# A change to a kernel

A Trainium2 kernel in Tile. Each change is traced through the code before it is run; then its result is given, and at the end why.

## The inputs

From the reference program:

~~~python
D_MODEL = 1024
BATCH = 1
SEQ = 256
DEPTH = 2
GRID_W = 64
CTX_LEN = 256
EPS = 1e-6
N_MOD = 6
ATTN_HEADS = 8
ATTN_KV_HEADS = 2
HEAD_DIM = 64
AXIS_DIM = HEAD_DIM // 2
ROPE_THETA = 10000.0
Q_BLOCK = 128
SSM_HEADS = 8
SSM_HEAD_DIM = 64
SSM_D_INNER = SSM_HEADS * SSM_HEAD_DIM
SSM_GROUPS = 2
SSM_STATE = 64
SSM_CONV_W = 3
SSM_CHUNK = 128
SSM_CONV_DIM = SSM_D_INNER + 2 * SSM_GROUPS * SSM_STATE
Q_DIM = ATTN_HEADS * HEAD_DIM
KV_DIM = ATTN_KV_HEADS * HEAD_DIM
IDX_K = Q_DIM
IDX_V = IDX_K + KV_DIM
IDX_Z = IDX_V + KV_DIM
IDX_XBC = IDX_Z + SSM_D_INNER
IDX_DT = IDX_XBC + SSM_CONV_DIM
IN_PROJ_DIM = IDX_DT + 2 * SSM_HEADS
MIX_OUT_DIM = Q_DIM + SSM_D_INNER
SC_CONV_W = 3
FFN_HIDDEN = -(-(8 * D_MODEL) // (3 * 256)) * 256
N_EVEN = (DEPTH + 1) // 2
N_ODD = DEPTH // 2
DEPTH_2 = 1
HG_HEADS = 4
HG_HEAD_DIM = 128
HG_WIDTH = HG_HEADS * HG_HEAD_DIM
DN_HEADS = 4
DN_HEAD_DIM = 128
DN_WIDTH = DN_HEADS * DN_HEAD_DIM
MIX_WIDTH = HG_WIDTH + DN_WIDTH
HG_CHUNK = 32
def setup_inputs(seed=0):
    out = dict(first_inputs(seed))
    for name, value in second_inputs(seed + 1).items():
        if name != "x":
            out[name + "_2"] = value
    return out
def setup_inputs(seed=0):
    import zlib
    import numpy as np
    out = dict(_drawn_inputs(seed))
    spreads = {}
    factors = {'ctx': 2.712,
     'hy_q_norm': 8.0,
     'hy_k_norm': 8.0,
     'hy_conv_b': 5.29,
     'hy_d_skip': 5.712,
     'hy_ssm_norm': 3.952,
     'ctx_2': 4.111,
     'c_ctx_2': 6.227,
     'norm1_w_2': 8.0,
     'norm2_w_2': 5.552,
     'hg_norm_w_2': 8.0,
     'dn_norm_w_2': 8.0,
     'b_group_2': 8.0,
     'b_expert_2': 53.019,
     'final_norm_w_2': 7.98}
    for name, (base, spread) in spreads.items():
        noise = np.random.default_rng([zlib.crc32(name.encode()), seed]).standard_normal(out[name].shape)
        drawn = base * np.exp(spread * noise) if base else spread * noise
        out[name] = jnp.asarray(drawn.astype(out[name].dtype))
    for name, factor in factors.items():
        out[name] = (out[name] * factor).astype(out[name].dtype)
    return out
~~~

## The kernel

This version passes the check below. Parts that the changes do not touch are left out, as marked.

~~~python
from contextlib import ExitStack, nullcontext
import numpy as np
import concourse.bass as bass
import concourse.tile as tile
from concourse import mybir
from concourse._compat import with_exitstack
F32 = mybir.dt.float32
F32R = mybir.dt.float32r
U32 = mybir.dt.uint32
I32 = mybir.dt.int32
AF = mybir.ActivationFunctionType
ALU = mybir.AluOpType
AX = mybir.AxisListType
PSUM = bass.MemoryType.PSUM
DRAM = bass.MemoryType.DRAM
P = 128
D = 1024
KT = D // P
# ... lines 19 to 41 left out
_SOFF, _SW = _offsets(_CST)
_SA = _SOFF["ui"][0]
# ... lines 44 to 52 left out
def _constants():
# ... lines 54 to 66 left out
    row, col = np.floor(tok / 64), tok % 64
# ... lines 68 to 85 left out
def _pack(inputs):
# ... lines 87 to 94 left out
    cols = {
# ... lines 96 to 101 left out
        "dtw": mat(a["hy_w_in"][0][:, 2048:]),
# ... lines 103 to 105 left out
        "rw": mat(np.concatenate([a["w_group_2"][0], a["w_expert_2"][0]], axis=1)),
        "abw": mat(a["w_in_2"][0][:, 4608:]),
    }
    out["cols"] = np.ascontiguousarray(np.concatenate([cols[n] for n, _ in _COLS], axis=1))
# ... lines 110 to 115 left out
    out["rows"] = np.ascontiguousarray(np.concatenate([rows[n].reshape(1, -1) for n, _ in _ROWS], axis=1))
    out["bias"] = np.ascontiguousarray(
        np.concatenate([a["ada_b"], a["b_mod_2"]], axis=0).reshape(3, 3, 4, 512))
    out["cst"] = _constants()
    return out
@with_exitstack
def tile_model(ctx: ExitStack, tc: tile.TileContext, aps: dict, out: bass.AP, dbg=None):
    nc = tc.nc
    stop = (dbg or {}).get("stop")
    cp = ctx.enter_context(tc.tile_pool(name="cp", bufs=1))
    ring = ctx.enter_context(tc.tile_pool(name="ring", bufs=1))
    sp = ctx.enter_context(tc.tile_pool(name="sp", bufs=2))
    dram = ctx.enter_context(tc.tile_pool(name="dram", bufs=1, space=DRAM))
    NRAW, NHL, NMW, NAHEAD = 3, 3, 14, 20
    MORE = ((64, 32), (96, 64), (160, 64), (224, 32))
    states = ctx.enter_context(ExitStack())
    stp = states.enter_context(tc.tile_pool(name="states", bufs=1, side="right"))
    cols_sb = stp.tile([P, _CW], F32, name="cols_sb")
    rows_sb = stp.tile([P, _RW], F32, name="rows_sb")
# ... lines 135 to 141 stand in the diff
        return cols_sb[:, o:o + w]
    def row(n):
        o, w = _ROFF[n]
        return rows_sb[:, o:o + w]
    def cs(n):
        o, w = _SOFF[n]
        return cst[0][:, o:o + w] if o < _SA else cst[1][:, o - _SA:o - _SA + w]
    ident, ones = cs("ident"), cs("ones")
    tagsel = ["A"]
    psum = {}
    pst = ctx.enter_context(ExitStack())
    def banks(**tags):
# ... lines 154 to 160 stand in the diff
    side = []
    rate = [1]
    def pool(name):
        return tc.tile_pool(name=name, bufs=1, side="right" if tagsel[0] == "F" else "left")
    def pump(n=1):
        for _ in range(n):
            if not side or tagsel[0] != "A":
                return
            tagsel[0] = "F"
            for _ in range(len(side)):
                g = side.pop(0)
                try:
                    r = next(g)
                    side.append(g)
                    if r != "idle":
                        break
                except StopIteration:
                    break
            tagsel[0] = "A"
    def drain():
        while side:
            pump()
    def mm(o, l, r, start=True, stop=True):
        return nc.tensor.matmul(o, l, r, start=start, stop=stop)
    def mm3(o, l, r, start, stop):
        mm(o, l[0], r[0], start, False)
        mm(o, l[0], r[1], False, False)
        mm(o, l[1], r[0], False, stop)
    def f32(a):
        return a.bitcast(F32)
    cidx = [0]
    def evict(o, i):
        cidx[0] += 1
        if cidx[0] % 2:
            nc.scalar.copy(o, i)
# ... lines 196 to 203 stand in the diff
        nc.sync.dma_start(v, src)
        return v
    def wsplit(raw, a, n):
        r = 1024 // n
        out = []
        for k0 in range(0, a, r):
            m = min(r, a - k0)
            hl = ring.tile([P, 2, 1024], F32R, tag="whl", name="whl", bufs=NHL)
            hi, lo = [hl[:, i, :m * n].rearrange("p (a n) -> p a n", a=m) for i in range(2)]
            split_to(hi, lo, raw[:, k0:k0 + m, :])
            out += [(hi[:, k, :], lo[:, k, :]) for k in range(m)]
        return out
    def wtile(src, a, n):
        r = wsplit(raw_tile(src, a, n), a, n)
        pump(rate[0])
# ... lines 219 to 223 left out
    def rsq(o, i, scale, eps, shape=None):
        nc.gpsimd.tensor_scalar(o, i, scale, eps, op0=ALU.mult, op1=ALU.add)
# ... lines 226 to 232 left out
    S = [stp.tile([P, 2, 4, P], F32, name=n) for n in ("Shg", "Sdn")]
    gvs = ctx.enter_context(ExitStack())
    gvp = gvs.enter_context(tc.tile_pool(name="gv", bufs=1, side="right"))
    csil = {}
    for s, (a, b) in (("1", ("c1", "c1c")), ("2", ("c2", "c2c"))):
        t = gvp.tile([P, KT, 32], F32, name="csil" + s)
        nc.gpsimd.memset(t, 0.0)
        nc.scalar.activation(t[:, :, 0], col(a), AF.Silu)
        nc.scalar.activation(t[:, :, 1], col(b), AF.Silu)
        csil[s] = t
    MATS = [(aps["ada_w"][0], "1"), (aps["ada_w"][1], "1"), (aps["w_mod_2"], "2")]
    def run(g):
        try:
            while True:
# ... lines 247 to 252 stand in the diff
        bs = gvp.tile([4, 512], F32, tag="gvb", name="gvb", bufs=1)
# ... lines 254 to 260 stand in the diff
        for g in range(4):
            mm(o[32 * g:32 * g + 32, :], cs("sel")[:4, g * 32:(g + 1) * 32], bs, False, True)
        r = gvp.tile([P, 512], F32, tag="gvr", name="gvr", bufs=1)
        nc.scalar.copy(r, o)
        return r
    def gv_cols(r, nr, name):
        t = bank()
        for j in range(4):
            nc.tensor.transpose(t[:, j * P:(j + 1) * P], r[:, j * P:(j + 1) * P], ident)
        v = t.rearrange("p (j g r) -> p r g j", j=4, g=4)
        outs = []
        for i in range(nr):
            c = cp.tile([P, 4, 4], F32, name=f"{name}_{i}")
            nc.vector.tensor_copy(c, v[:, i])
            outs.append(c.rearrange("p g j -> p (g j)"))
# ... lines 276 to 285 left out
    def need(k):
        while k not in MOD:
            pump()
# ... lines 289 to 302 left out
        nc.vector.scalar_tensor_tensor(a, sc, 1.0, nw, op0=ALU.add, op1=ALU.mult)
# ... lines 304 to 307 left out
        nc.scalar.activation(jk, x, AF.Square, accum_out=ss)
# ... lines 309 to 315 left out
        nc.scalar.activation(jk, x, AF.Square, accum_out=o)
# ... lines 317 to 321 left out
    def norm_steps(a, sh, hi, lo, src=None, xsplit=None):
        with pool("nrm") as np_:
# ... lines 324 to 336 left out
            for b in range(2):
                dg.append(np_.tile([P, P], F32, name=f"dg{b}"))
# ... lines 339 to 350 left out
            if xsplit is not None:
                for b in range(2):
                    n = np_.tile([P, D], F32, tag="xn", name="xn", bufs=2)
                    nc.scalar.activation(n, xs[b], AF.Copy, scale=rs[:, b:b + 1])
                    nc.vector.tensor_copy(xsplit[b][0], n)
                    nc.vector.tensor_sub(xsplit[b][1], n, f32(xsplit[b][0]))
    X = [cp.tile([P, D], F32, name=f"x{b}") for b in range(2)]
    for b in range(2):
        nc.gpsimd.dma_start(X[b], aps["x"][b * P:(b + 1) * P, :])
    def residual(b, n, o, g, tp):
        t = tp.tile([P, 512], F32, tag="rt", name="rt", bufs=2)
        nc.vector.tensor_mul(t, o, g[:, n * 512:(n + 1) * 512])
        x = X[b][:, n * 512:(n + 1) * 512]
        nc.vector.tensor_add(x, x, t)
        square_sum(SSQ[:, b, n:n + 1], x, t)
    def out_proj(w, lh, ll, gd, first=None, after=None):
        with tc.tile_pool(name="op", bufs=1) as op:
            g = bc_row(gd, op)
            for n in range(2):
                o = [bank() for _ in range(2)]
                for k0 in (0, 4):
                    wt = first(n) if first is not None and k0 == 0 else wtile(wsrc(w, k0, 4, n * 512, 512), 4, 512)
# ... lines 373 to 375 left out
                    for k, b in kb:
                        mm3(o[b], (lh[:, k0 + k, b * P:(b + 1) * P], ll[:, k0 + k, b * P:(b + 1) * P]),
                            wt[k], k0 + k == 0, k0 + k == KT - 1)
                    if n and not k0 and after is not None:
                        after(0, op)
                for b in range(2):
                    residual(b, n, o[b], g, op)
            if after is not None:
                after(1, op)
    def dump(name, ap):
        if dbg is not None and name in dbg:
            nc.gpsimd.dma_start(dbg[name], ap)
    def hybrid(begin):
        w = aps["hy_w_in"]
        with ExitStack() as stack:
            hp = stack.enter_context(tc.tile_pool(name="hy", bufs=1))
            proj = ExitStack()
            hh = proj.enter_context(tc.tile_pool(name="hyh", bufs=1))
            hi = hh.tile([P, KT, 512], F32R, name="h_hi")
            lo = hh.tile([P, KT, 512], F32R, name="h_lo")
            with tc.tile_pool(name="nrm0", bufs=1) as np_:
                xT = np_.tile([P, KT, 512], F32, name="xT")
                for s in range(2):
                    xn = []
                    for b in range(2):
                        n = np_.tile([P, D], F32, tag="xn", name="xn", bufs=4)
                        x = X[b]
                        if s:
                            x = n
                            nc.gpsimd.dma_start(x, aps["ctx"][b * P:(b + 1) * P, :])
                        rs = rstd_of(x, np_)
                        nc.vector.tensor_scalar(n, x, rs, None, op0=ALU.mult)
                        xn.append(n)
                    for k in range(0, KT, 2):
                        t = bank()
                        for j in range(2):
                            for b in range(2):
# ... lines 413 to 426 stand in the diff
            xbc = [sd.tile([P, 512], F32, name=f"xbc{f}") for f in range(6)]
            def conv(f, o):
                cw = col("hcw").rearrange("p (f j) -> p f j", f=6)
                t = hs.tile([P, 512], F32, tag="rp", name="cv", bufs=3)
                nc.scalar.activation(t, o, AF.Identity, bias=col("hcb")[:, f:f + 1], scale=cw[:, f, 1:2])
                t2 = t.rearrange("p (s t) -> p s t", s=2)
                o2 = o.rearrange("p (s t) -> p s t", s=2)
                nc.vector.scalar_tensor_tensor(t2[:, :, 1:], o2[:, :, :255], cw[:, f, 0:1], t2[:, :, 1:],
                                               op0=ALU.mult, op1=ALU.add)
# ... lines 436 to 450 stand in the diff
                for k0 in range(0, KT, nk):
                    wt = wtile(wsrc(w, k0, nk, 1280 + f0 * P, nf * P), nk, nf * P)
                    for k in range(nk):
                        kk = k0 + k
# ... lines 455 to 460 stand in the diff
            rope_s = hp.tile([P, 2, 2, 64], F32, name="rope_s")
            for i, n in enumerate(("qn", "kn")):
                g = row(n)
                for b in range(2):
                    nc.gpsimd.tensor_mul(rope_c[:, i, b, :], cs("cos")[:, b * 64:(b + 1) * 64], g)
                    s = cs("sin")[:, b * 64:(b + 1) * 64]
                    nc.gpsimd.tensor_mul(rope_s[:, i, b, 0::2], s[:, 0::2], g[:, 1::2])
                    nc.gpsimd.tensor_mul(rope_s[:, i, b, 1::2], s[:, 1::2], g[:, 0::2])
            gy = hp.tile([P, 4, 256], F32, name="gy")
            side.append(ssd(sd, xbc, dtT, gy))
            def rope(x, nh, i, b, dst):
                c = rope_c[:, i, b, :].unsqueeze(1).to_broadcast([P, nh, 64])
                s = rope_s[:, i, b, :].unsqueeze(1).to_broadcast([P, nh, 64])
                t = hs.tile([P, 512], F32, tag="rp", name="rp", bufs=3)
                t = t[:, :nh * 64].rearrange("p (h d) -> p h d", h=nh)
                nc.vector.tensor_mul(dst, x, c)
                nc.vector.tensor_mul(t[:, :, 0::2], x[:, :, 1::2], s[:, :, 0::2])
                nc.vector.tensor_mul(t[:, :, 1::2], x[:, :, 0::2], s[:, :, 1::2])
                nc.vector.tensor_add(dst, dst, t)
            v_sb = hp.tile([P, 4, P], F32, name="v_sb")
            kd = [hp.tile([P, 512], F32, name=f"kd{j}") for j in range(2)]
            pump(2)
            wt = wtile(wsrc(w, 0, 8, 512, 256), 8, 256)
            kvo = [bank() for _ in range(2)]
            for k in range(KT):
                for b in range(4):
                    mm3(kvo[b // 2][:, (b % 2) * 256:(b % 2 + 1) * 256],
                        (hi[:, k, b * P:(b + 1) * P], lo[:, k, b * P:(b + 1) * P]),
                        wt[k], k == 0 and b % 2 == 0, k == KT - 1 and b % 2 == 1)
            for b in range(4):
                kv = kvo[b // 2][:, (b % 2) * 256:(b % 2 + 1) * 256]
                kp = kv[:, 0:P].rearrange("p (h d) -> p h d", h=2)
                nc.scalar.copy(v_sb[:, b, :], kv[:, P:256])
                sq = hs.tile([P, 512], F32, tag="rp", name="sq", bufs=3)[:, :P].rearrange("p (h d) -> p h d", h=2)
                nc.scalar.activation(sq, kp, AF.Square)
                ss = hs.tile([P, 2], F32, tag="kss", name="kss", bufs=2)
                nc.vector.tensor_reduce(ss, sq, axis=AX.X, op=ALU.add)
                rk = hs.tile([P, 2], F32, tag="krs", name="krs", bufs=2)
                rsq(rk, ss, 1.0 / 64, EPS)
                kn = hs.tile([P, 2, 64], F32, tag="kn", name="kn", bufs=2)
                nc.vector.tensor_mul(kn, kp, rk.unsqueeze(2).to_broadcast([P, 2, 64]))
                k2 = hs.tile([P, 2, 2, 64], F32, tag="k2", name="k2", bufs=2)
# ... lines 503 to 506 left out
                nc.vector.tensor_copy(k2[:, :, 1, :], k2[:, :, 0, :])
                t = bank()
                for j in range(2):
                    nc.tensor.transpose(t[:, j * P:(j + 1) * P], k2[:, j].rearrange("p u d -> p (u d)"), ident)
                for j in range(2):
                    nc.scalar.copy(kd[j][:, b * P:(b + 1) * P], t[:, j * P:(j + 1) * P])
                pump()
            qT = hp.tile([P, 4, 256], F32, name="qT")
            rq = hp.tile([P, 2, 8], F32, name="rq")
            o = [bank() for _ in range(2)]
            for k0 in (0, 4):
                wt = wtile(wsrc(w, k0, 4, 0, 512), 4, 512)
                for k in range(4):
                    for b in range(2):
                        mm3(o[b], (hi[:, k0 + k, b * P:(b + 1) * P], lo[:, k0 + k, b * P:(b + 1) * P]),
                            wt[k], k0 + k == 0, k0 + k == KT - 1)
                pump()
            for b in range(2):
                qp = o[b].rearrange("p (h d) -> p h d", h=8)
                sq = hs.tile([P, 8, 64], F32, tag="rp", name="sq", bufs=3)
                nc.scalar.activation(sq, qp, AF.Square)
                ss = hs.tile([P, 8], F32, tag="qss", name="qss", bufs=2)
                nc.vector.tensor_reduce(ss, sq, axis=AX.X, op=ALU.add)
                rsq(rq[:, b, :], ss, 1.0 / 64, EPS)
                nc.vector.tensor_scalar(rq[:, b, :], rq[:, b, :], 0.125, None, op0=ALU.mult)
                qr = hs.tile([P, 8, 64], F32, tag="qr", name="qr", bufs=2)
                rope(qp, 8, 0, b, qr)
                t = bank()
                qf = qr.rearrange("p h d -> p (h d)")
                for j in range(4):
                    nc.tensor.transpose(t[:, j * P:(j + 1) * P], qf[:, j * P:(j + 1) * P], ident)
                nc.scalar.copy(qT[:, :, b * P:(b + 1) * P], t.rearrange("p (j t) -> p j t", j=4))
                pump()
            zs = hp.tile([P, 4, 256], F32, name="zs")
            o = [bank() for _ in range(2)]
            for k0 in (0, 4):
                wt = wtile(wsrc(w, k0, 4, 768, 512), 4, 512)
                for k in range(4):
                    for f in range(4):
                        mm3(o[f // 2][:, (f % 2) * 256:(f % 2 + 1) * 256],
                            (wt[k][0][:, f * P:(f + 1) * P], wt[k][1][:, f * P:(f + 1) * P]),
                            (hi[:, k0 + k, :256], lo[:, k0 + k, :256]),
                            k0 + k == 0 and f % 2 == 0, k0 + k == KT - 1 and f % 2 == 1)
                pump()
            for f in range(2):
                nc.scalar.activation(zs[:, 2 * f:2 * f + 2, :].rearrange("p f t -> p (f t)"), o[f], AF.Silu)
            proj.close()
            h2 = stack.enter_context(tc.tile_pool(name="h2", bufs=1))
            mt_hi = h2.tile([P, KT, 256], F32R, name="mt_hi")
            mt_lo = h2.tile([P, KT, 256], F32R, name="mt_lo")
            at = stack.enter_context(tc.tile_pool(name="at", bufs=1))
            def step(n):
                pump(n)
                if not side and not started:
                    sds.close()
# ... lines 562 to 594 stand in the diff
            sq = zs
            nc.scalar.activation(sq, gy, AF.Square)
            o = bank("gn")
            for b in range(2):
# ... lines 599 to 606 left out
            for b in range(2):
                for g in range(2):
                    mm(o[:, g * 256 + b * P:g * 256 + (b + 1) * P],
                       ss[:, 2 * b + g:2 * b + g + 1].to_broadcast([P, P]), ident)
            for j in range(4):
                nc.vector.scalar_tensor_tensor(gy[:, j, :], gy[:, j, :], col("ssn")[:, j:j + 1],
                                               o[:, (j // 2) * 256:(j // 2 + 1) * 256], op0=ALU.mult, op1=ALU.mult)
            split_to(mt_hi[:, 4:8, :], mt_lo[:, 4:8, :], gy)
            wo = aps["hy_w_out"]
            def first(n):
                raw = ring.tile([P, 2048], F32, tag="raw", name="raw", bufs=NRAW)
                rv = raw.rearrange("p (a n) -> p a n", a=4)
                for kv in range(2):
                    nc.sync.dma_start(rv[64 * kv:64 * kv + 64],
                                      wo[kv * 256:(kv + 1) * 256, n * 512:(n + 1) * 512]
                                      .rearrange("(g d) n -> d g n", d=64))
                return wsplit(rv, 4, 512)
            out_proj(wo, mt_hi, mt_lo, need("g1_0"), first)
    def ssd(hp, xbc, dtT, gy):
        t = bank("dtt")
        for b in range(4):
            nc.tensor.transpose(t[:, b * 16:(b + 1) * 16], dtT[:, b * P:(b + 1) * P], ident[:16, :16])
# ... lines 629 to 671 left out
        for b in (2, 3, 0, 1):
# ... lines 673 to 675 left out
            evict(xt[:, b, :], t)
        yield
        def states(dr, blks):
            o = bank("st")
            for i, b in enumerate(blks):
# ... lines 681 to 687 left out
        S = {}
        for dr in range(2):
# ... lines 690 to 693 left out
        for dr in range(2):
# ... lines 695 to 700 left out
        for j in range(4):
            G = {}
            for dr in range(2):
                e = hp.tile([P, 256], F32, tag=f"e{dr}", name="e", bufs=2)
                E[dr] = e
                for i in range(2):
                    h = j + 4 * i
                    c = dr * 8 + h
# ... lines 709 to 715 stand in the diff
                    nc.scalar.activation(g, g, AF.Exp)
                    G[dr, i] = g
                    nc.scalar.activation(e[64 * i:64 * i + 64, :], o[64 * i:64 * i + 64, :256], AF.Exp)
                last = (127, 128)[dr]
                s1 = S[dr, 1 - dr]
                nc.vector.scalar_tensor_tensor(s1[:, j, :], S[dr, dr][:, j, :], e[:, last:last + 1], s1[:, j, :],
                                               op0=ALU.mult, op1=ALU.add)
                nc.vector.tensor_mul(e, e, cT[:, :256])
                yield
            for i in range(2):
# ... lines 726 to 732 stand in the diff
                    nc.vector.scalar_tensor_tensor(m, G[0, i][:, b, :], dt[:, b, h:h + 1], cs("ui"),
                                                   op0=ALU.mult, op1=ALU.mult)
                    nc.vector.scalar_tensor_tensor(m2, G[1, i][:, b, :], dt[:, b, 8 + h:9 + h], cs("li"),
                                                   op0=ALU.mult, op1=ALU.mult)
                    nc.gpsimd.tensor_add(m, m, m2)
                    nc.gpsimd.tensor_mul(m, m, cb[:, b, i, :])
                    y = o[q0:q0 + 64, b * P:(b + 1) * P]
# ... lines 740 to 742 left out
                nc.vector.scalar_tensor_tensor(gy[q0:q0 + 64, h // 2, :], xbc[h // 2][q0:q0 + 64, :256],
                                               col("dsk")[q0:q0 + 64, h // 2:h // 2 + 1], o[q0:q0 + 64, :256],
                                               op0=ALU.mult, op1=ALU.add)
                yield
    def softplus(o, x, pool, name):
        t = pool.tile(list(x.shape), F32, name=name + "_sp")
        nc.scalar.activation(t, x, AF.Abs)
        nc.scalar.activation(t, t, AF.Exp, scale=-1.0)
        nc.scalar.activation(t, t, AF.Ln, bias=1.0)
        nc.vector.scalar_tensor_tensor(o, x, 0.0, t, op0=ALU.max, op1=ALU.add)
    def ffn(i, a, sh):
        wg, wu, wd = aps["ffn_w_gate"][i], aps["ffn_w_up"][i], aps["ffn_w_down"][i]
        with tc.tile_pool(name=f"ff{i}", bufs=1) as fp:
# ... lines 756 to 758 left out
            with tc.tile_pool(name=f"fg{i}", bufs=1) as gp:
                ac = [gp.tile([P, D], F32, name=f"ac{b}") for b in range(2)]
# ... lines 761 to 763 left out
                def down(c0, n, th, tl, last):
# ... lines 765 to 814 left out
    def shortconv(a, sh, g1):
        w = aps["sc_w_in"]
        cw = col("scw").rearrange("p (f j) -> p f j", f=8)
        with tc.tile_pool(name="sc", bufs=1) as sc:
# ... lines 819 to 850 left out
    def final(i):
        with tc.tile_pool(name=f"fn{i}", bufs=1) as fp:
# ... lines 853 to 885 left out
        nc.scalar.activation(lf, lf, AF.Exp, scale=-1.0)
        nc.scalar.activation(lf, lf, AF.Ln, bias=1.0)
        nc.vector.scalar_tensor_tensor(kf, f, 0.0, lf, op0=ALU.max, op1=ALU.add)
        nc.vector.scalar_tensor_tensor(lf, f, 0.0, lf, op0=ALU.min, op1=ALU.subtract)
        nc.scalar.activation(kf, kf, AF.Exp, scale=-1.0)
# ... lines 891 to 923 left out
    def hg_tiles(hp):
        def big(n):
            return hp.tile([P, 4, 256], F32, name=n)
        A, U = [[big(f"{n}{d}") for d in range(2)] for n in "AU"]
# ... lines 928 to 930 left out
    def hg_raw(hi, lo, raw, i):
        U, q = raw[1:3]
        po = yield from proj_T(aps["w_in_2"], (1536, 2048, 0)[i], hi, lo)
        for j, o in enumerate(po):
            hs = slice(2 * j, 2 * j + 2)
# ... lines 936 to 939 left out
    def hg_gates(raw, hp, bufs):
        A, U = raw[:2]
# ... lines 942 to 945 left out
        for d in range(2):
            for j in range(2):
                hs = slice(2 * j, 2 * j + 2)
# ... lines 949 to 963 left out
    def hg_core(A, U, q, v, g, S, mh, ml, res):
        with tc.tile_pool(name="hgl", bufs=1) as hp:
            def big(n):
                return hp.tile([P, 4, 256], F32, tag=n, name=n, bufs=1)
            at = [hp.tile([P, 4, P], F32, name=f"at{c}") for c in range(2)]
            ax = [U[c][:, :, :P] for c in range(2)]
            def scores(kk, qq, cross=False):
                out = []
                for c in range(2):
                    o = bank("hs", "H")
                    for h in range(4):
                        s0 = ((1 - c) if cross else c) * P
                        mm(o[:, h * P:(h + 1) * P], kk[:, h, s0:s0 + P], qq[:, h, c * P:(c + 1) * P])
                    out.append(o.rearrange("p (h t) -> p h t", h=4))
                return out
            kk, k2 = big("kk"), big("qq")
# ... lines 980 to 984 left out
            for lv in range(8):
# ... lines 986 to 989 left out
                kk, qq = big("kk"), big("qq")
# ... lines 991 to 1045 left out
    def dn_conv(i, hi, lo, lat, res, dp, hp, bufs):
        cw = col("dcw").rearrange("p (f j) -> p f j", f=12)
        po = yield from proj_T(aps["w_in_2"], 2560 + 512 * i, hi, lo)
        raw = []
        for o in po:
            raw.append(hp.tile([P, 2, 256], F32, tag="scr", name="raw", bufs=bufs))
            evict(raw[-1], o)
        def taps():
            r = dp.tile([P, 4, 256], F32, tag="q" if i == 0 else "big", name=f"qkv{i}", bufs=1 if i == 0 else 2)
            for j, o in enumerate(raw):
# ... lines 1056 to 1076 left out
                hs = slice(2 * j, 2 * j + 2)
# ... lines 1078 to 1093 left out
    def dn_core(res, S, lat, dp, both):
# ... lines 1095 to 1097 left out
        with pool("dn") as hp:
# ... lines 1099 to 1108 left out
            be = hp.tile([P, 2, 8], F32, name="be")
# ... lines 1110 to 1127 left out
            def sc(name):
# ... lines 1129 to 1131 left out
            Y, AT, WT, A, Q = {}, {}, {}, {}, {}
# ... lines 1133 to 1139 left out
            def begin(c):
                for dr in range(2):
                    A[c, dr] = hp.tile([P, 4, P], F32, tag="a", name="a", bufs=4 if both else 2)
                    decays(A[c, dr], c, dr, nc.gpsimd)
                    yield
            def setup(c):
# ... lines 1146 to 1149 left out
                for dr in range(2):
# ... lines 1151 to 1158 left out
                    m0 = cs("xm")[:, 0:P].bitcast(U32).unsqueeze(1).to_broadcast([P, 4, P])
# ... lines 1160 to 1177 left out
            def join(cs_, lv):
                m = 1 << lv
                gs = [(c, dr) for c in cs_ for dr in range(2)]
                for c in cs_:
                    T = {}
                    for g in gs:
                        if g[0] != c:
                            continue
                        T[g] = hp.tile([P, 4, P], F32, tag="T", name="T", bufs=2)
# ... lines 1187 to 1223 left out
            knT = hp.tile([P, 4, 256], F32, tag="kv", name="knT", bufs=1)
# ... lines 1225 to 1251 left out
            if lat:
# ... lines 1253 to 1259 left out
                rq = hp.tile([P, 8], F32, name="rq2")
# ... lines 1261 to 1267 left out
            vt = hp.tile([P, 8, P], F32, tag="kv", name="vt", bufs=1)
# ... lines 1269 to 1277 left out
            for step in range(2):
                for dr in range(2):
# ... lines 1280 to 1283 left out
                    kd = None
                    if not lat or step == 0:
                        kd = sc("kd")
# ... lines 1287 to 1296 left out
                    if lat:
# ... lines 1298 to 1301 left out
                            O[c] = hp.tile([P, 4, P], F32, tag="T", name="o", bufs=2)
# ... lines 1303 to 1308 left out
                        po = bank("dno")
# ... lines 1310 to 1326 left out
            if lat:
                yield from wait("done")
# ... lines 1329 to 1345 left out
    def mixer2(Shg, Sdn, a, sh):
        w = aps["w_in_2"]
        with tc.tile_pool(name="m2", bufs=1) as mp, ExitStack() as right:
# ... lines 1349 to 1354 left out
            with tc.tile_pool(name="hgr", bufs=1) as rp:
                hv = rp
                NS = 2
                raw = hg_tiles(rp)
# ... lines 1359 to 1366 left out
                gates = hg_gates(raw, hv, NS)
# ... lines 1368 to 1379 left out
                po = run(proj_tok(w, 4096, hi, lo))
# ... lines 1381 to 1390 left out
            if stop != "mx2":
                wload.extend(wloader(moes.enter_context(tc.tile_pool(name="mw", bufs=1, side="right"))))
                wload[1](NMW)
            out_proj(aps["w_out_2"], hi, lo, MOD["g1_2"], after=after)
    def router(a, sh):
# ... lines 1396 to 1406 left out
        def after(n, op):
            if n == 0:
                acc.extend([bank("lg", "H") for _ in range(2)])
            for b in range(2):
# ... lines 1411 to 1413 left out
                xT = op.tile([P, 4, P], F32, tag="xT", name="xT", bufs=2)
# ... lines 1415 to 1424 left out
    def route(lg, rp):
# ... lines 1426 to 1448 left out
        gm, G = first_max(lg[:, :, 0:4], 2, "g")
# ... lines 1450 to 1474 left out
    def moe(a, sh, lg, rsx):
        with tc.tile_pool(name="moe", bufs=1) as mp:
            pos = mp.tile([P, 2, 16], F32, name="pos")
            gate = mp.tile([P, 2, 16], F32, name="gates")
# ... lines 1479 to 1516 left out
            with tc.tile_pool(name="rt", bufs=1) as rp:
# ... lines 1518 to 1535 left out
                of = rp.tile([P, len(MORE)], F32, name="of")
# ... lines 1537 to 1539 left out
    def wloader(wp):
# ... lines 1541 to 1549 left out
        def ahead(n):
            while len(queue) < n and cnt[0] < len(srcs):
# ... lines 1552 to 1555 left out
                    t = ring.tile([P, 2048], F32, tag="whl", name="mwl", bufs=NHL)
                else:
                    t = ring.tile([P, 2048], F32, tag="raw", name="mwr", bufs=NRAW)
                src = srcs[cnt[0]]
# ... lines 1560 to 1574 left out
    def experts(out_, start, rsx, pos, gate, over, oh, xg, onehot, newx, gather):
        take, ahead = wload
        with tc.tile_pool(name="ex", bufs=1) as mp:
# ... lines 1578 to 1593 left out
            def hidden(x, w, S=64):
                o = bank("gu", "U")
                c = 4 * S
                for k in range(KT):
                    for g in range(P // S):
                        last = mm(o[rows(g, S), :2 * c], x[:, k, :], w[k // 2][:, :, k % 2, g * c:(g + 1) * c],
# ... lines 1600 to 1604 left out
            def down(sl, w, h, oh, e, tag, S=64, fill=None):
                G, c = P // S, 8 * S
# ... lines 1607 to 1612 left out
                for j in range(S // 32):
                    last = nc.tensor.transpose(t[:, j * P:(j + 1) * P], sl[:, j * P:(j + 1) * P], ident)
# ... lines 1615 to 1627 left out
            def gated(y, o, gs, h, S=64):
                G, c = P // S, 8 * S
# ... lines 1630 to 1642 left out
            def more(e, w, p, S):
                G = P // S
# ... lines 1645 to 1678 left out
            words, done = [word(0)], [None]
            prev = None
            for e in range(16):
# ... lines 1682 to 1691 left out
                sl, last = hidden(xg[:, :, rows(h)], w)
# ... lines 1693 to 1717 left out
            for b in range(2):
                for n in range(2):
                    c = slice(n * 512, (n + 1) * 512)
                    nc.vector.scalar_tensor_tensor(X[b][:, c], out_[b][n], rs[:, b:b + 1], w[:, c],
                                                   op0=ALU.mult, op1=ALU.mult)
                    nc.sync.dma_start(out[b * P:(b + 1) * P, c], X[b][:, c])
    def stopped(s):
# ... lines 1725 to 1727 left out
        for b in range(2):
            nc.sync.dma_start(out[b * P:(b + 1) * P, :], X[b])
        return True
    def gemvs():
        yield from mods(0, (1, 2))
        if stop != "hy":
            yield from mods(2, (0,))
            yield from mods(1, (0, 1, 2))
            yield from mods(2, (1, 2))
    def context(S):
        while "c1_2" not in MOD:
            yield "idle"
        c = MOD["c1_2"][1]
        yield from mixer2_ctx(*S, acol(c[:, 8:16], col("n12"), "a2c"), c[:, 0:8])
    def begin():
        side.append(gemvs())
        if stop not in ("hy", "ffn0", "sc", "ffn1", "fn1"):
            side.append(context(S))
        rate[0] = 2
    hybrid(begin)
    if stopped("hy"):
        return
    ffn(0, acol(need("sc2_0"), col("nf0"), "af0"), MOD["sh2_0"])
    if stopped("ffn0"):
        return
    rate[0] = 2
    c = need("c1_1")[0]
    shortconv(acol(c[:, 8:16], col("nm1"), "a1"), c[:, 0:8], need("g1_1"))
    if stopped("sc"):
        return
    ffn(1, acol(need("sc2_1"), col("nf1"), "af1"), need("sh2_1"))
# ... lines 1759 to 1762 left out
    banks(A=4, F=2, H=2)
# ... lines 1764 to 1768 left out
    a2m = acol(MOD["sc2_2"], col("n22"), "a2m")
    after, *rout = router(a2m, MOD["sh2_2"])
    c = MOD["c1_2"][0]
    mixer2(*S, acol(c[:, 8:16], col("n12"), "a2l"), c[:, 0:8])
    if stopped("mx2"):
        return
    banks(A=4, U=1, D=1, F=1, G=1)
# ... lines 1776 to 1789 left out
~~~

## The check

Each version is built for the chip and then run in the instruction-level simulator with its race detector on. The run must end, and the outputs must be finite and agree with the reference within bounds. A version can fail by a data race, a semaphore race, a deadlock, NaN or inf, wrong values, a read of memory that it has not written, or a refusal by the build. The simulator fills memory that was never written with NaN and refuses most reads of bytes that still belong to an earlier tile. Tile gives a tile its slot at its first write; tiles of one tag take their slots in the order in which the code first writes them, while other ready work may be reordered; a deadlock over slots is found when the kernel is built.

## Change 1, to the kernel above

~~~diff
--- before.py
+++ after.py
@@ -135,7 +135,6 @@
     cst = (cp.tile([P, _SA], F32, name="cst"), stp.tile([P, _SW - _SA], F32, name="cst2"))
     nc.sync.dma_start(cols_sb, aps["cols"])
     nc.sync.dma_start(cst[0], aps["cst"][:, :_SA])
-    nc.sync.dma_start(cst[1], aps["cst"][:, _SA:])
     nc.gpsimd.dma_start(rows_sb, aps["rows"].to_broadcast([P, _RW]))
     def col(n):
         o, w = _COFF[n]
@@ -154,7 +153,7 @@
         pst.close()
         psum["pool"] = pst.enter_context(tc.tile_pool(name="ps" + "".join(tags), bufs=1, space=PSUM))
         psum["tags"] = tags
-    banks(A=5, F=2, G=1)
+    banks(A=4, F=1, Y=1, T=1, G=1)
     def bank(name="b", tag=None):
         t = tag or tagsel[0]
         return psum["pool"].tile([P, 512], F32, tag=t, name=name, bufs=psum["tags"][t])
@@ -196,8 +195,7 @@
         else:
             nc.vector.tensor_copy(o, i)
     def split_to(hi, lo, src):
-        nc.scalar.copy(hi, src)
-        nc.vector.tensor_sub(lo, src, f32(hi))
+        return nc.scalar.copy(hi, src), nc.vector.tensor_sub(lo, src, f32(hi))
     def raw_tile(src, a, n):
         raw = ring.tile([P, 2048], F32, tag="raw", name="raw", bufs=NRAW)
         v = raw[:, :a * n].rearrange("p (a n) -> p a n", a=a)
@@ -247,6 +245,7 @@
                 next(g)
         except StopIteration as e:
             return e.value
+    dmas = []
     def gemv(m, s):
         w, cn = MATS[m]
         o = bank("gv", "G")
@@ -254,7 +253,7 @@
         nc.gpsimd.dma_start(bs, aps["bias"][m, s])
         for kt in range(KT):
             raw = ring.tile([P, 2048], F32, tag="raw", name="raw", bufs=NRAW)
-            nc.sync.dma_start(raw, w[kt * P:(kt + 1) * P, s * 2048:(s + 1) * 2048])
+            dmas.append(nc.sync.dma_start(raw, w[kt * P:(kt + 1) * P, s * 2048:(s + 1) * 2048]))
             for g in range(4):
                 mm(o[32 * g:32 * g + 32, :], csil[cn][:, kt, :], raw[:, g * 512:(g + 1) * 512], kt == 0, False)
             yield
@@ -413,14 +412,23 @@
                                 nc.tensor.transpose(t[:, (2 * j + b) * P:(2 * j + b + 1) * P],
                                                     xn[b][:, (k + j) * P:(k + j + 1) * P], ident)
                         evict(xT[:, k:k + 2, s * 256:(s + 1) * 256], t.rearrange("p (k t) -> p k t", k=2))
+                dwh = hh.tile([P, KT * 16], F32R, name="dwh")
+                dwl = hh.tile([P, KT * 16], F32R, name="dwl")
+                split_to(dwh, dwl, col("dtw"))
                 run(mods(0, (0,)))
+                with tc.issue_after(dmas[-1].ins):
+                    nc.sync.dma_start(cst[1], aps["cst"][:, _SA:])
                 m0 = MOD["c1_0"]
                 ac = [acol(m0[s][:, 8:16], col("nm0"), f"a0_{s}") for s in range(2)]
+                done = []
                 for k in range(KT):
-                    for s in range(2):
-                        v = xT[:, k, s * 256:(s + 1) * 256]
-                        nc.vector.tensor_scalar(v, v, ac[s][:, k:k + 1], m0[s][:, k:k + 1], op0=ALU.mult, op1=ALU.add)
-                    split_to(hi[:, k, :], lo[:, k, :], xT[:, k, :])
+                    v = [xT[:, k, s * 256:(s + 1) * 256] for s in range(2)]
+                    with tc.issue_after(done[k - 2][1].ins) if k > 1 else nullcontext():
+                        nc.vector.tensor_scalar(v[0], v[0], ac[0][:, k:k + 1], m0[0][:, k:k + 1], op0=ALU.mult,
+                                                op1=ALU.add)
+                    with tc.issue_after(done[k - 2][0].ins) if k > 1 else nullcontext():
+                        nc.scalar.activation(v[1], v[1], AF.Identity, scale=ac[1][:, k:k + 1], bias=m0[1][:, k:k + 1])
+                    done.append(split_to(hi[:, k, :], lo[:, k, :], xT[:, k, :]))
             hs = proj.enter_context(tc.tile_pool(name="hys", bufs=1))
             sds = stack.enter_context(ExitStack())
             sd = sds.enter_context(tc.tile_pool(name="ssd", bufs=1, side="right"))
@@ -436,15 +444,8 @@
                 nc.vector.scalar_tensor_tensor(t2[:, :, :255], o2[:, :, 1:], cw[:, f, 2:3], t2[:, :, :255],
                                                op0=ALU.mult, op1=ALU.add)
                 nc.scalar.activation(xbc[f], t, AF.Silu)
-            dwh = hs.tile([P, KT * 16], F32R, name="dwh")
-            dwl = hs.tile([P, KT * 16], F32R, name="dwl")
-            split_to(dwh, dwl, col("dtw"))
-            o = bank("dtT")
-            for k in range(KT):
-                mm3(o[:16, :], (dwh[:, k * 16:(k + 1) * 16], dwl[:, k * 16:(k + 1) * 16]),
-                    (hi[:, k, :], lo[:, k, :]), k == 0, k == KT - 1)
+            od = bank("dtT")
             dtT = sd.tile([16, 512], F32, name="dtT")
-            nc.scalar.copy(dtT, o[:16, :])
             for f0, nf in ((4, 2), (0, 4)):
                 o = [bank() for _ in range(nf)]
                 nk = 4 if nf == 4 else 8
@@ -455,6 +456,11 @@
                         for f in range(nf):
                             mm3(o[f], (wt[k][0][:, f * P:(f + 1) * P], wt[k][1][:, f * P:(f + 1) * P]),
                                 (hi[:, kk, :], lo[:, kk, :]), kk == 0, kk == KT - 1)
+                        if f0 == 4:
+                            mm3(od[:16, :], (dwh[:, kk * 16:(kk + 1) * 16], dwl[:, kk * 16:(kk + 1) * 16]),
+                                (hi[:, kk, :], lo[:, kk, :]), kk == 0, kk == KT - 1)
+                if f0 == 4:
+                    nc.scalar.copy(dtT, od[:16, :])
                 for f in range(nf):
                     conv(f0 + f, o[f])
             rope_c = hp.tile([P, 2, 2, 64], F32, name="rope_c")
@@ -562,33 +568,43 @@
                     started.append(True)
                     begin()
             started = []
-            for b in range(2):
-                po = bank("pv")
-                for kv in range(2):
+            def scores(b, h):
+                q0 = 64 * (h % 2)
+                s = bank("sc")
+                last = mm(s, qT[q0:q0 + 64, h // 2, b * P:(b + 1) * P], kd[h // 4][q0:q0 + 64, :])
+                nb = at.tile([P, 1], F32, tag="nb", name="nb", bufs=4)
+                nc.vector.tensor_reduce(nb, s, axis=AX.X, op=ALU.max)
+                nc.vector.tensor_scalar(nb, nb, rq[:, b, h:h + 1], -1.0, op0=ALU.mult, op1=ALU.mult)
+                e = at.tile([P, 512], F32, tag="e", name="e", bufs=3)
+                l = at.tile([P, 1], F32, tag="l", name="l", bufs=4)
+                nc.scalar.activation(e, s, AF.Exp, bias=nb, scale=rq[:, b, h:h + 1], accum_out=l)
+                nc.vector.reciprocal(l, l)
+                nc.vector.tensor_scalar(e, e, l, None, op0=ALU.mult)
+                return e, last
+            heads = [(b, h) for b in range(2) for h in range(8)]
+            ahead = [scores(*heads[0])]
+            for i, (b, h) in enumerate(heads):
+                kv, g = divmod(h, 4)
+                if h == 0:
+                    po = bank("pv")
+                if g == 0:
                     pt = at.tile([P, 4, 4, P], F32, tag="pt", name="pt", bufs=2)
-                    for g in range(4):
-                        h = kv * 4 + g
-                        q0 = 64 * (h % 2)
-                        s = bank("sc")
-                        mm(s, qT[q0:q0 + 64, h // 2, b * P:(b + 1) * P], kd[kv][q0:q0 + 64, :])
-                        nb = at.tile([P, 1], F32, tag="nb", name="nb", bufs=4)
-                        nc.vector.tensor_reduce(nb, s, axis=AX.X, op=ALU.max)
-                        nc.vector.tensor_scalar(nb, nb, rq[:, b, h:h + 1], -1.0, op0=ALU.mult, op1=ALU.mult)
-                        e = at.tile([P, 512], F32, tag="e", name="e", bufs=2)
-                        l = at.tile([P, 1], F32, tag="l", name="l", bufs=4)
-                        nc.scalar.activation(e, s, AF.Exp, bias=nb, scale=rq[:, b, h:h + 1], accum_out=l)
-                        nc.vector.reciprocal(l, l)
-                        nc.vector.tensor_scalar(e, e, l, None, op0=ALU.mult)
-                        t = bank()
-                        for j in range(4):
-                            nc.tensor.transpose(t[:, j * P:(j + 1) * P], e[:, j * P:(j + 1) * P], ident)
-                        evict(pt[:, :, g, :], t.rearrange("p (j t) -> p j t", j=4))
-                        step(rate[0])
+                if i + 1 < len(heads):
+                    ahead.append(scores(*heads[i + 1]))
+                e = ahead.pop(0)[0]
+                with tc.issue_after(ahead[-1][1].ins) if ahead else nullcontext():
+                    t = bank("tr", "T")
+                    for j in range(4):
+                        nc.tensor.transpose(t[:, j * P:(j + 1) * P], e[:, j * P:(j + 1) * P], ident)
+                    evict(pt[:, :, g, :], t.rearrange("p (j t) -> p j t", j=4))
+                step(rate[0])
+                if g == 3:
                     for j in range(4):
                         mm(po[64 * kv:64 * kv + 64, :], v_sb[:, j, kv * 64:(kv + 1) * 64],
                            pt[:, j].rearrange("p g t -> p (g t)"), j == 0, j == 3)
-                pv = po.rearrange("p (g t) -> p g t", g=4)
-                split_to(mt_hi[:, 0:4, b * P:(b + 1) * P], mt_lo[:, 0:4, b * P:(b + 1) * P], pv)
+                if h == 7:
+                    pv = po.rearrange("p (g t) -> p g t", g=4)
+                    split_to(mt_hi[:, 0:4, b * P:(b + 1) * P], mt_lo[:, 0:4, b * P:(b + 1) * P], pv)
             while not started:
                 step(1)
             nc.vector.tensor_mul(gy, gy, zs)
@@ -709,7 +725,7 @@
                     o = bank("rb")
                     for b in range(2):
                         mm(o[:, b * P:(b + 1) * P], da[:, b, c:c + 1].to_broadcast([P, P]), tri[dr])
-                    g = hp.tile([P, 2, P], F32, tag=f"g{dr}{i}", name="g", bufs=1)
+                    g = hp.tile([P, 2, P], F32, tag=f"g{dr}{i}", name="g", bufs=2)
                     for b in range(2):
                         nc.vector.tensor_scalar(g[:, b, :], o[:, b * P:(b + 1) * P], cum[:, b, c:c + 1],
                                                 0.0, op0=ALU.subtract, op1=ALU.min)
@@ -726,7 +742,7 @@
                 h = j + 4 * i
                 p0 = 64 * i
                 q0 = 64 * (h % 2)
-                o = bank("yo")
+                o = bank("yo", "Y")
                 for b in range(2):
                     m = hp.tile([P, P], F32, tag="mf", name="mf", bufs=2)
                     m2 = hp.tile([P, P], F32, tag="mb", name="mb", bufs=2)
~~~

### Trace

1. The hunks, in order.
   - The `cst[1]` load leaves the head of the kernel.
   - `banks(A=5, F=2, G=1)` becomes `banks(A=4, F=1, Y=1, T=1, G=1)`.
   - `split_to` returns its two instructions.
   - `dmas` collects the gemv weight loads.
   - `dwh`/`dwl` move into `hh`. The `cst[1]` load follows `mods(0,(0,))` under `issue_after`. The modulation of `xT` is split between Vector and Scalar.
   - The dt product moves into the `f0 == 4` pass as bank `od`.
   - Attention is software-pipelined by one head, with `e` at 3 buffers and transposes in tag `T`.
   - In `ssd`, `g` gets 2 buffers and `yo` uses tag `Y`.

2. Bank total: 4+1+1+1+1 = 8. The Trainium skill's PSUM page gives 8 banks of 2 KiB per partition, and each tile is `[P, 512]` F32, one bank. The set fits exactly. Later `banks(...)` calls lack `T` and `Y`, but those tags are used only in `hybrid` and `ssd`, which end before those calls.

3. `cst[1]`: who reads it before its load? `cs` returns a view of it for offsets from `ui` on. `ident` and `ones` are views taken at the top. The first mods call runs `cs("sel")[:4, ...]` inside `gemv`, ahead of the new load in the code. If `sel` lay past `ui`, that would read unwritten bytes. The `_CST` table is left out, so this stays unsettled. `cos`, `sin`, `ui`, `li` and `xm` are read in code after the load, and their dependency on the DMA is tracked. `dmas[-1]` exists, because mods has just run eight loads on the sync queue, the same queue as the new DMA.

4. Modulation, k = 0, 1: `nullcontext`. k = 2: the Vector op is held behind `done[0][1]`, a Vector subtraction, and the Scalar op behind `done[0][0]`, a Scalar copy. k = 7 names `done[5]`. Each edge points backwards on its own engine, so no cycle forms. Columns 0:256 and 256:512 are disjoint, and `split_to` reads both after their writers. Identity with scale and bias computes the same affine value from `[P,1]` operands, which the ScalarE page allows.

5. The dt product: does it start and stop once? For f0 = 4, `nk` = 8, so k0 takes only 0 and kk runs 0..7. Start falls at 0 and stop at 7. The operand slices are `kk*16`, up to 128 columns. `dwh` and `dwl` are written earlier in `hh`, which lives until `proj.close()`. Tag A holds `od` plus two, three of 4. The next pass needs four, and they are freed by the `dtT` copy and the two convs, none of which depends on the next pass. This closes.

6. Attention by hand. Before the loop there is scores(0,0). At i = 0, s1 is made and e0 is transposed. At i = 3, s4 is made, e3 is transposed, and then `po` gets its first write. At i = 7, s8 (b=1, h=0) is made, then the second half of `po` is written and read. At i = 15 nothing is added, `ahead` is empty after the pop, and `nullcontext` is taken. Live `e` tiles: the third slot permits e(i+1) while e(i) and e(i-1) are live, and e(i-2) was released by earlier transposes. Each `s` is released by its reduce and Exp. Tag A holds `po` and at most a few `s`, and the readers of an `s` never wait on a later A tile. The issue edge puts the transposes behind the next score matmul, which needs e(i) for nothing. `kd[h // 4]` equals the old `kd[kv]`. `T` has one bank, read by `evict` before the next head's transposes. No cycle here.

7. `ssd` with one F bank. Each `rb` is written by two matmuls and read by `tensor_scalar` twice and Exp once, all before the next `rb` in code. `yo` in `Y` is read by the final `scalar_tensor_tensor`, then reused. Both are sequential. The setup banks at 629 to 700 are partly left out. `g` grows by 4 x 1 KiB and `e` in `at` by 2 KiB. The totals cannot be formed.

8. What else uses tag F? `pump` sets `tagsel[0] = "F"` around every side generator, and `begin` appends `gemvs()` and `context(S)`. `context` calls `mixer2_ctx` once `c1_2` is in MOD. The only printed rebanking, `banks(A=4, F=2, H=2)`, comes after `hybrid`, `ffn(0)`, `shortconv` and `ffn(1)`. `gemvs` makes `c1_2` early, in `mods(2, (0,))`, so the context work starts with the first bank set, now F=1.

9. Does that work hold two banks at once? The mixer stages show `po = yield from proj_T(...)` followed by `for j, o in enumerate(po)`, with `hs = slice(2*j, 2*j+2)`. That is four heads of 256 tokens in two banks returned together. `dn_conv` evicts them only after the return. A token-major projection of 256 tokens by 512 columns also spans two banks, one per token block. In the visible projections of this shape, such as z with `o[f // 2]` and q with `o[b]`, both banks are opened at k = 0 and closed at k = 7.

10. With one slot and that order, the k = 0 matmul of the second tile waits for the first tile's release. That release waits for the first tile's readers. They wait for its k = 7 matmul, which needs later weight tiles. Those weights go through the `raw` ring (3 slots) and the `whl` ring (3 slots). A `whl` slot is released only when its matmuls into both banks have run, the blocked one included. That would be a circular wait that reordering cannot open. If `proj_T` finished one bank before opening the other, with `wtile(..., 8, 256)` per bank, the second would merely wait for the evict. The bodies of `proj_T`, `proj_tok` and `mixer2_ctx` are left out, so the cycle is likely but not certain.

11. `gv_cols` also takes an F bank while the context generator may be suspended with one open. This adds contention, but its own readers free its bank.

12. Also in tag A, `ffn` and `shortconv` had five banks and now have four. Their bank use is left out.

13. Weighing. The reordered attention, the dt product and the modulation edges all close. The weak place is the single F bank left for the context mixer, whose projections return two banks at a time. A build-time slot deadlock is the foremost risk. An early read through `cs("sel")` ranks second, because it needs an unfavourable constant layout. If the projections fill their banks in turn, the version should pass, with the riskiest access then being the late `cst[1]` load, closed by its tracked dependency.

Verdict before the run: it deadlocks (chance of passing: 46 in 100).

### Result

The version deadlocked.

~~~text
DeadlockException: Deadlock detected!
Tile gvb_2678 (needed by I-2679, InstDMACopy from kernel.py::253) is waiting for a slot of tag 'gvb' (without tag= or offset=, a tile's tag is its name) of pool 'gv' (bufs=1); all of that tag's slots are held by gvb_2102.
Tile b_2355 (needed by I-2367, InstMatmult from kernel.py::183) is waiting for a slot of tag 'F' of pool 'psAFYTG' (bufs=1); all of that tag's slots are held by b_2354.
Tile whl_2431 (needed by I-2432, InstTensorCopy from kernel.py::198) is waiting for a slot of tag 'whl' (without tag= or offset=, a tile's tag is its name) of pool 'ring' (bufs=3); all of that tag's slots are held by whl_2358, whl_2361, whl_2428.
Tile raw_2580 (needed by I-2581, InstDMACopy from kernel.py::202) is waiting for a slot of tag 'raw' (without tag= or offset=, a tile's tag is its name) of pool 'ring' (bufs=3); all of that tag's slots are held by raw_2426, raw_2502, raw_2524.
If the tiles on a line above must be live at the same time, raise bufs= for their tag or give some of them another tag.
  line 1803, in kernel: _build(nc, packed)
  line 1796, in _build: with tile.TileContext(nc, schedule_with_timeline_sim=True) as tc:
~~~

## Trying a fix

Step 10 found this cycle: b_2355 waits for the single F bank held by b_2354, whl_2431 waits behind whl_2358, whl_2361 and whl_2428, and raw_2580 and gvb_2678 wait too. F needs its second bank back; folding Y into F supplies it and keeps T.

~~~diff
--- before.py
+++ after.py
@@ -154,5 +154,5 @@
         psum["pool"] = pst.enter_context(tc.tile_pool(name="ps" + "".join(tags), bufs=1, space=PSUM))
         psum["tags"] = tags
-    banks(A=4, F=1, Y=1, T=1, G=1)
+    banks(A=4, F=2, T=1, G=1)
     def bank(name="b", tag=None):
         t = tag or tagsel[0]
@@ -743,5 +743,5 @@
                 p0 = 64 * i
                 q0 = 64 * (h % 2)
-                o = bank("yo", "Y")
+                o = bank("yo")
                 for b in range(2):
                     m = hp.tile([P, P], F32, tag="mf", name="mf", bufs=2)
~~~

The count is 4+2+1+1 = 8 banks. Both F tiles of a context projection can be open together, as before the change, and yo again shares F with rb, also as before. What remains new is A at four: the printed hybrid passes fit it, but ffn and shortconv are mostly left out. The late cst[1] load is a smaller risk that the deadlock may have hidden. Chance of passing: 80 in 100.

The patched version passed the check.

The run confirms that the set of 8 banks with `F=2` builds and passes; the patched version was not run on a chip. The patch cures the fault and gives up only the bank `Y`, and with it the freedom of `yo` from the `F` slots; `T=1` and the rest of the change stay, so `A` at four is not all that remains new in the banks. The forecast's "Both F tiles of a context projection" is a guess at left-out bodies, since the message names no generator for the two `F` tiles.

## Why change 1 failed

The deciding rule is in the message: a tile's first write waits for a free slot of its tag. A second bank opened before the first is evicted therefore needs a second slot where the first bank's release depends on work that is held up behind the second's first write; no reordering of ready work opens such a wait. Here the `whl` ring makes that link: its slots are held until the matmuls into both banks have run. That reading rests on step 10, since the code of the two banks is left out. Before the change `F=2` gave that slot to the generators that `pump` runs, and `yo` drew on the same two. The change took one of them for `Y`, which helps only `ssd`.

On a chip. The build stops while the instructions are being ordered, so no program exists and nothing reaches a chip.

The trace in hindsight. Steps 8 to 10 decided it: one `F` slot, two banks taken together, and the weight rings behind them. The result bears out the condition that step 10 left open, since a second `F` bank did wait while the first was held. That the two belong to a context projection stays likely, because the bodies of `proj_T`, `proj_tok` and `mixer2_ctx` are left out.

Step 8 is false where it calls `banks(A=4, F=2, H=2)` the only printed rebanking: `banks(A=4, U=1, D=1, F=1, G=1)` is printed too, after `mixer2`. The conclusion stands, since both come after `hybrid`.

The patched version keeps the late `cst[1]` load and passes, so the early read through `cs("sel")` that step 3 feared does not occur. It also keeps four `A` banks, so step 12's doubt about `ffn` and `shortconv` is answered by the same run.

To carry over. When a change reduces the PSUM slots of a tag that suspended generators share, count how many banks one generator opens before it evicts the first, and follow the weight rings that the blocked matmul holds.
